# Rework of the closing norm: the last feature's squares, the spread of the reciprocal roots and the final y stores

A Trainium2 kernel in raw Bass, reviewed for correctness before it was run.

## The reference

~~~python
import math
import jax, jax.numpy as jnp
from jax import lax
import numpy as np
D_MODEL = 1024
BATCH = 1
SEQ = 512
DEPTH = 1
DEC_BATCH = 1
DEC_SEQ = 64
PAST_LEN = 512
CHUNK = 64
HEAD_DIM = 64
A_HEADS = 8
A_KV_HEADS = 2
A_GROUP = A_HEADS // A_KV_HEADS
WINDOW = 128
WIN_CHUNKS = WINDOW // CHUNK
B_HEADS = 4
D_FF = 2816
ROPE_THETA = 10000.0
RMS_EPS = 1e-6
Q_BLOCK = 128
A_Q_COLS = A_HEADS * HEAD_DIM
A_KV_COLS = A_KV_HEADS * HEAD_DIM
B_QK_COLS = 2 * B_HEADS * HEAD_DIM
B_V_COLS = B_HEADS * 2 * HEAD_DIM
IN_COLS = A_Q_COLS + 2 * A_KV_COLS + 2 * B_QK_COLS + B_V_COLS
MIX_WIDTH = A_Q_COLS + B_V_COLS
SCALE = HEAD_DIM ** -0.5
NEG = -1e30
kernel_name = "hybrid_swa_sink_diff_attn_macaron_step"
def rmsnorm(x, g):
    xf = x.astype(jnp.float32)
    y = xf * lax.rsqrt(jnp.mean(xf * xf, axis=-1, keepdims=True) + RMS_EPS)
    return (y * g.astype(jnp.float32)).astype(x.dtype)
def swiglu(x, wg, wu, wd):
    return (jax.nn.silu(x @ wg) * (x @ wu)) @ wd
def rope(x, pos):
    half = HEAD_DIM // 2
    inv = ROPE_THETA ** (-jnp.arange(half, dtype=jnp.float32) / half)
    ang = pos.astype(jnp.float32)[:, None] * inv[None, :]
    cos, sin = jnp.cos(ang)[:, None, :], jnp.sin(ang)[:, None, :]
    xf = x.astype(jnp.float32)
    x1, x2 = xf[..., :half], xf[..., half:]
    return jnp.concatenate([x1 * cos - x2 * sin, x2 * cos + x1 * sin], axis=-1).astype(x.dtype)
def sink_softmax(s, sink):
    m = jnp.maximum(jnp.max(s, axis=-1, keepdims=True), sink)
    p = jnp.exp(s - m)
    return p / (jnp.sum(p, axis=-1, keepdims=True) + jnp.exp(sink - m))
def swa_prompt(q, k, v, sinks):
    b, s = q.shape[:2]
    nc = s // CHUNK
    qc = q.reshape(b, nc, CHUNK, A_KV_HEADS, A_GROUP, HEAD_DIM)
    def band(t):
        tc = t.reshape(b, nc, CHUNK, A_KV_HEADS, HEAD_DIM)
        tp = jnp.pad(tc, ((0, 0), (WIN_CHUNKS, 0), (0, 0), (0, 0), (0, 0)))
        return jnp.concatenate([tp[:, j:j + nc] for j in range(WIN_CHUNKS + 1)], axis=2)
    kb, vb = band(k), band(v)
    key_chunk = jnp.arange(nc)[:, None] - WIN_CHUNKS + jnp.arange(WIN_CHUNKS + 1)[None, :]
    valid = jnp.repeat(key_chunk >= 0, CHUNK, axis=1)
    sc = jnp.einsum('bcqkgd,bcskd->bckgqs', qc, kb, preferred_element_type=jnp.float32) * SCALE
    sc = jnp.where(valid[None, :, None, None, None, :], sc, NEG)
    p = sink_softmax(sc, sinks.astype(jnp.float32).reshape(1, 1, A_KV_HEADS, A_GROUP, 1, 1))
    o = jnp.einsum('bckgqs,bcskd->bcqkgd', p.astype(v.dtype), vb)
    return o.reshape(b, s, A_Q_COLS)
def swa_sample(q, k_all, v_all, sinks):
    b, t = q.shape[:2]
    sc = jnp.einsum('btkgd,bskd->bkgts', q, k_all, preferred_element_type=jnp.float32) * SCALE
    p = sink_softmax(sc, sinks.astype(jnp.float32).reshape(1, A_KV_HEADS, A_GROUP, 1, 1))
    o = jnp.einsum('bkgts,bskd->btkgd', p.astype(v_all.dtype), v_all)
    return o.reshape(b, t, A_Q_COLS)
def diff_weights(sc, lam):
    p = jax.nn.softmax(sc, axis=-1)
    p = p.reshape(p.shape[0], B_HEADS, 2, p.shape[2], p.shape[3])
    return p[:, :, 0] - lam * p[:, :, 1]
def diff_prompt(q, k, v, lam):
    b, s = q.shape[:2]
    nq = s // Q_BLOCK
    qb = q.reshape(b, nq, Q_BLOCK, 2 * B_HEADS, HEAD_DIM).transpose(1, 0, 2, 3, 4)
    key_chunk = jnp.arange(s) // CHUNK
    def one_block(args):
        qblk, i = args
        q_chunk = (i * Q_BLOCK + jnp.arange(Q_BLOCK)) // CHUNK
        sc = jnp.einsum('bqnd,bsnd->bnqs', qblk, k, preferred_element_type=jnp.float32) * SCALE
        sc = jnp.where(key_chunk[None, :] <= q_chunk[:, None], sc, NEG)
        a = diff_weights(sc, lam)
        return jnp.einsum('bhqs,bshe->bqhe', a.astype(v.dtype), v)
    o = lax.map(one_block, (qb, jnp.arange(nq)))
    return o.transpose(1, 0, 2, 3, 4).reshape(b, s, B_HEADS, 2 * HEAD_DIM)
def diff_sample(q, k_all, v_all, lam):
    sc = jnp.einsum('btnd,bsnd->bnts', q, k_all, preferred_element_type=jnp.float32) * SCALE
    a = diff_weights(sc, lam)
    return jnp.einsum('bhts,bshe->bthe', a.astype(v_all.dtype), v_all)
def layer(x, pos, cache, lp, lam_init):
    (g_ffn1, w1g, w1u, w1d, g_mix, w_in, sinks, lq1, lk1, lq2, lk2,
     g_subln, w_out, g_ffn2, w2g, w2u, w2d) = lp
    b, s = x.shape[:2]
    h = x + 0.5 * swiglu(rmsnorm(x, g_ffn1), w1g, w1u, w1d)
    u = rmsnorm(h, g_mix)
    proj = u @ w_in
    cuts = [int(c) for c in np.cumsum([A_Q_COLS, A_KV_COLS, A_KV_COLS, B_QK_COLS, B_QK_COLS])]
    qa, ka, va, qb, kb, vb = jnp.split(proj, cuts, axis=-1)
    qa = rope(qa.reshape(b, s, A_HEADS, HEAD_DIM), pos).reshape(b, s, A_KV_HEADS, A_GROUP, HEAD_DIM)
    ka = rope(ka.reshape(b, s, A_KV_HEADS, HEAD_DIM), pos)
    va = va.reshape(b, s, A_KV_HEADS, HEAD_DIM)
    qb = rope(qb.reshape(b, s, 2 * B_HEADS, HEAD_DIM), pos)
    kb = rope(kb.reshape(b, s, 2 * B_HEADS, HEAD_DIM), pos)
    vb = vb.reshape(b, s, B_HEADS, 2 * HEAD_DIM)
    lq1f, lk1f = lq1.astype(jnp.float32), lk1.astype(jnp.float32)
    lq2f, lk2f = lq2.astype(jnp.float32), lk2.astype(jnp.float32)
    lam = jnp.exp(jnp.sum(lq1f * lk1f)) - jnp.exp(jnp.sum(lq2f * lk2f)) + lam_init
    if cache is None:
        oa = swa_prompt(qa, ka, va, sinks)
        ob = diff_prompt(qb, kb, vb, lam)
        keep = min(WINDOW, s)
        new = (ka[:, s - keep:], va[:, s - keep:], kb, vb)
    else:
        ca_k, ca_v, cb_k, cb_v = cache
        keep = ca_k.shape[1]
        ka_all = jnp.concatenate([ca_k, ka], axis=1)
        va_all = jnp.concatenate([ca_v, va], axis=1)
        oa = swa_sample(qa, ka_all, va_all, sinks)
        ob = diff_sample(qb, jnp.concatenate([cb_k, kb], axis=1), jnp.concatenate([cb_v, vb], axis=1), lam)
        new = (ka_all[:, -keep:], va_all[:, -keep:], kb, vb)
    ob = (rmsnorm(ob, g_subln) * (1.0 - lam_init)).reshape(b, s, B_V_COLS)
    h = h + jnp.concatenate([oa, ob], axis=-1) @ w_out
    h = h + 0.5 * swiglu(rmsnorm(h, g_ffn2), w2g, w2u, w2d)
    return h, new
def setup_inputs(seed: int = 0) -> dict:
    key = jax.random.key(seed)
    ks = jax.random.split(key, 24)
    nrm = jax.random.normal
    a_cache = min(WINDOW, PAST_LEN)
    return {
        "x_prompt": nrm(ks[0], (BATCH, SEQ, D_MODEL), jnp.float32),
        "x_sample": nrm(ks[1], (DEC_BATCH, DEC_SEQ, D_MODEL), jnp.float32),
        "cache_a_k": nrm(ks[2], (DEPTH, DEC_BATCH, a_cache, A_KV_HEADS, HEAD_DIM), jnp.float32),
        "cache_a_v": nrm(ks[3], (DEPTH, DEC_BATCH, a_cache, A_KV_HEADS, HEAD_DIM), jnp.float32),
        "cache_b_k": nrm(ks[4], (DEPTH, DEC_BATCH, PAST_LEN, 2 * B_HEADS, HEAD_DIM), jnp.float32),
        "cache_b_v": nrm(ks[5], (DEPTH, DEC_BATCH, PAST_LEN, B_HEADS, 2 * HEAD_DIM), jnp.float32),
        "ffn1_norm": 1.0 + 0.02 * nrm(ks[6], (DEPTH, D_MODEL), jnp.float32),
        "ffn1_w_gate": nrm(ks[7], (DEPTH, D_MODEL, D_FF), jnp.float32) * D_MODEL ** -0.5,
        "ffn1_w_up": nrm(ks[8], (DEPTH, D_MODEL, D_FF), jnp.float32) * D_MODEL ** -0.5,
        "ffn1_w_down": nrm(ks[9], (DEPTH, D_FF, D_MODEL), jnp.float32) * D_FF ** -0.5,
        "mix_norm": 1.0 + 0.02 * nrm(ks[10], (DEPTH, D_MODEL), jnp.float32),
        "w_in": nrm(ks[11], (DEPTH, D_MODEL, IN_COLS), jnp.float32) * D_MODEL ** -0.5,
        "attn_sinks": 0.5 * nrm(ks[12], (DEPTH, A_HEADS), jnp.float32),
        "lambda_q1": 0.1 * nrm(ks[13], (DEPTH, HEAD_DIM), jnp.float32),
        "lambda_k1": 0.1 * nrm(ks[14], (DEPTH, HEAD_DIM), jnp.float32),
        "lambda_q2": 0.1 * nrm(ks[15], (DEPTH, HEAD_DIM), jnp.float32),
        "lambda_k2": 0.1 * nrm(ks[16], (DEPTH, HEAD_DIM), jnp.float32),
        "subln_norm": 1.0 + 0.02 * nrm(ks[17], (DEPTH, 2 * HEAD_DIM), jnp.float32),
        "w_out": nrm(ks[18], (DEPTH, MIX_WIDTH, D_MODEL), jnp.float32) * MIX_WIDTH ** -0.5,
        "ffn2_norm": 1.0 + 0.02 * nrm(ks[19], (DEPTH, D_MODEL), jnp.float32),
        "ffn2_w_gate": nrm(ks[20], (DEPTH, D_MODEL, D_FF), jnp.float32) * D_MODEL ** -0.5,
        "ffn2_w_up": nrm(ks[21], (DEPTH, D_MODEL, D_FF), jnp.float32) * D_MODEL ** -0.5,
        "ffn2_w_down": nrm(ks[22], (DEPTH, D_FF, D_MODEL), jnp.float32) * D_FF ** -0.5,
        "final_norm": 1.0 + 0.02 * nrm(ks[23], (D_MODEL,), jnp.float32),
    }
def reference(x_prompt, x_sample, cache_a_k, cache_a_v, cache_b_k, cache_b_v,
              ffn1_norm, ffn1_w_gate, ffn1_w_up, ffn1_w_down, mix_norm, w_in, attn_sinks,
              lambda_q1, lambda_k1, lambda_q2, lambda_k2, subln_norm, w_out,
              ffn2_norm, ffn2_w_gate, ffn2_w_up, ffn2_w_down, final_norm):
    past = cache_b_k.shape[2]
    pos_p = jnp.arange(x_prompt.shape[1])
    pos_s = past + jnp.arange(x_sample.shape[1])
    hp, hs = x_prompt, x_sample
    new_p, new_s = [], []
    for l in range(DEPTH):
        lp = (ffn1_norm[l], ffn1_w_gate[l], ffn1_w_up[l], ffn1_w_down[l], mix_norm[l], w_in[l],
              attn_sinks[l], lambda_q1[l], lambda_k1[l], lambda_q2[l], lambda_k2[l], subln_norm[l],
              w_out[l], ffn2_norm[l], ffn2_w_gate[l], ffn2_w_up[l], ffn2_w_down[l])
        lam_init = 0.8 - 0.6 * math.exp(-0.3 * l)
        hp, sp = layer(hp, pos_p, None, lp, lam_init)
        hs, ss = layer(hs, pos_s, (cache_a_k[l], cache_a_v[l], cache_b_k[l], cache_b_v[l]), lp, lam_init)
        new_p.append(sp)
        new_s.append(ss)
    y_prompt = rmsnorm(hp, final_norm)
    y_sample = rmsnorm(hs, final_norm)
    new_a_k_prompt = jnp.stack([t[0] for t in new_p])
    new_a_v_prompt = jnp.stack([t[1] for t in new_p])
    new_b_k_prompt = jnp.stack([t[2] for t in new_p])
    new_b_v_prompt = jnp.stack([t[3] for t in new_p])
    new_a_k_sample = jnp.stack([t[0] for t in new_s])
    new_a_v_sample = jnp.stack([t[1] for t in new_s])
    new_b_k_sample = jnp.stack([t[2] for t in new_s])
    new_b_v_sample = jnp.stack([t[3] for t in new_s])
    return (y_prompt, y_sample, new_a_k_prompt, new_a_v_prompt, new_b_k_prompt, new_b_v_prompt,
            new_a_k_sample, new_a_v_sample, new_b_k_sample, new_b_v_sample)
_drawn_inputs = setup_inputs
def setup_inputs(seed=0):
    import zlib
    import numpy as np
    out = dict(_drawn_inputs(seed))
    spreads = {}
    factors = {'ffn1_norm': 5.35,
     'mix_norm': 2.901,
     'attn_sinks': 64.0,
     'lambda_k1': 3.125,
     'lambda_k2': 2.813,
     'subln_norm': 40.203,
     'ffn2_norm': 23.699,
     'final_norm': 24.406,
     'cache_b_k': 8.0,
     'cache_b_v': 8.0}
    for name, (base, spread) in spreads.items():
        noise = np.random.default_rng([zlib.crc32(name.encode()), seed]).standard_normal(out[name].shape)
        drawn = base * np.exp(spread * noise) if base else spread * noise
        out[name] = __import__('jax').numpy.asarray(drawn.astype(out[name].dtype))
    for name, factor in factors.items():
        out[name] = (out[name] * factor).astype(out[name].dtype)
    return out
~~~

## The kernel before

This version passed the check below.

Parts that the change does not touch are left out, as marked.

~~~python
import concourse.bass as bass
import numpy as np
from concourse import mybir
from contextlib import ExitStack
FP32 = mybir.dt.float32
FP32R = mybir.dt.float32r
ALU = mybir.AluOpType
ACT = mybir.ActivationFunctionType
AX = mybir.AxisListType
P = 128
D_MODEL, D_FF = 1024, 2816
SEQ, DEC = 512, 64
TOK = SEQ + DEC
HALF = TOK // 2
HALF_TILES = -(-HALF // 128)
CHUNK, HEAD = 64, 64
PAST, A_PAST = 512, 128
KD = D_MODEL // P
KF = D_FF // P
PLAIN = 5
PAIRED = 8
TAIL_FROM = 2 * PAIRED
TAIL = KF - TAIL_FROM
KH = KD // 2
PAIRS = 4
B_HEADS = 4
SEQ_TILES = SEQ // P
TOK_TILES = SEQ_TILES + 1
V_COLS = 640
V_HALF = V_COLS // 2
V_K = KD // 2
RAW_SLOTS, BIG_SLOTS = 3, 2
RAW_SMALL, RAW_BIG = 1280, 1536
RAW_WIDTH = 4608
PART = KH * P
PARTS = 7
H_TILES = PAIRED // 2 * PARTS // 2
X_AT = H_TILES - KD
EPS = 1e-6
NEG = -1e30
SCALE = HEAD ** -0.5
LAM_INIT = 0.2
BANK = 512
TILES = ["ka", "qa0", "qa1", "qa2", "qa3"] + [f"{n}b{h}" for h in range(B_HEADS) for n in "kq"]
LEAD = 2
FILL_START = (3, 3)
FILL = ((0, 1), (1, 3), (0, 0), (3, 1), (0, 3), (2, 0), (1, 0), (1, 0), (1, 0), (1, 3), (1, 1), (1, 0), (1, 0), (1, 1), (5, 0), (3, 0), (1, 0), (4, 0), (0, 0), (4, 1), (0, 3), (0, 5), (3, 0), (0, 4), (3, 1), (0, 3), (0, 5), (5, 0), (0, 1), (2, 3), (1, 2), (0, 2), (4, 0), (0, 0), (3, 1), (0, 2), (1, 1), (2, 2), (4, 0), (2, 14))
ACT_SPLITS = (0, 3, 0, 2, 1, 2, 3, 2, 0, 2, 1, 0, 0, 1, 3, 4)
DVE_SPLITS = (1, 8, 7, 9, 0, 9, 3, 3, 2, 4, 6, 0, 9, 6, 4, 8)
ACT_ROOTS = (1, 0, 0, 0)
DVE_ROOTS = (1, 0, 1, 0)
ROOT_ROUNDS = (1, 1, 1, 4)
HEAD_ROUNDS = (2, 5, 3, 6)
EARLY_FIRST = 2
SCORES_FIRST = (5, 15, 16, 19, 24, 27, 29)
V_BLOCKS = 4
PERIODS = [("st", f) for f in range(PLAIN, PAIRED + 1)] + [("sd", 0, e) for e in range(KH)]
PERIODS += [("st", f) for f in range(PAIRED + 1, TAIL_FROM + 1)] + [("sd", 1, e) for e in range(KH)]
PERIODS += [("st", f) for f in range(TAIL_FROM + 1, KF)] + [("sd", 2, e) for e in range(KH - 1)]
N_PERIODS = len(PERIODS)
PERIOD_AT = {k: p for p, k in enumerate(PERIODS)}
BRIDGE = PERIOD_AT[("sd", 2, 0)]
SDS = sum(k[0] == "sd" for k in PERIODS)
ORDER = [KD - 2] + list(range(KD - 2)) + [KD - 1]
FINISHED = {BRIDGE: (0,), BRIDGE + 1: (1, 2), BRIDGE + 2: (3, 4)}
DOWN_SPLIT = 4
LATE = 2048
# ... lines 68 to 71 left out
FIRST_TILES = 2
FIRST_BLOCKS = [("qk", b) for b in range(FIRST_TILES)] + [("v", c) for c in range(V_BLOCKS)]
# ... lines 74 to 119 left out
LOAD, GROUP, UNIT, LANDING, ROOM = make_counts()
# ... lines 121 to 124 left out
H_EVENTS = [("B", 1), ("A", 1), ("A", 3), ("B", 3)]
# ... lines 126 to 134 left out
SPLIT_X, SPLIT_Y, SPLIT_Z = 0, 2176, 1024
SPLIT_LAST = 2560
GENERIC = FIRST_BLOCKS + [("qk", b) for b in range(FIRST_TILES, len(TILES))]
GENERIC += [(half, p) for half in ("oa", "ob") for p in range(KH)] + [("gu", 1, 0, 0), ("gu", 1, 0, 1), ("gu", 1, 1, 0)]
THREE_FROM = len(FIRST_BLOCKS)
# ... lines 140 to 163 left out
FILLERS = [(b, k) for b in range(len(TILES) + KH) for k in range(KD)]
LAST_FILLER = len(TILES) + KH
OA_FROM, OB_FROM = len(TILES) * KD, len(FILLERS)
# ... lines 167 to 171 left out
WARM_UP = 30
SPREAD_AT = 2
Y_GP = 2
# ... lines 175 to 237 left out
UNITS, ROUNDS, EVENTS = make_schedule()
# ... lines 239 to 267 left out
ACT_EVENTS = with_roots(with_splits(ACT_SPLITS), ACT_ROOTS)
DVE_EVENTS = with_roots(with_splits(DVE_SPLITS), DVE_ROOTS)
# ... lines 270 to 272 left out
def hybrid_step(nc, a, o):
    stack = ExitStack()
    with stack:
        def sb(name, shape, dt=FP32, where=stack):
            return where.enter_context(nc.sbuf_tensor(name, shape, dt))
        def sem(name):
            return stack.enter_context(nc.semaphore(name))
# ... lines 280 to 282 left out
        w_lo = sb("w_lo", [P, PARTS * PART], FP32R)
        rrow = sb("rrow", [P, TOK])
        side = sb("side", [P, 8, HALF])
        ones = sb("ones", [P, P])
        ident = sb("ident", [P, P])
        r_col = sb("r_col", [P, 2, 8])
        eps = sb("eps", [P, 1])
        gains = sb("gains", [P, 4, KD])
        with ExitStack() as ffn_mem:
# ... lines 292 to 296 left out
            gate = sb("gate", [P, TOK], FP32, ffn_mem)
        sq, ssq, h_even, up = (side[:, 2 * n:2 * n + 2, :].rearrange("p t n -> p (t n)") for n in range(4))
        pair_hi, pair_lo = (h.rearrange("p s (t n) -> p (s t) n", t=2) for h in (h_hi, h_lo))
        snaps = comb[:, 1]
# ... lines 301 to 309 left out
        with ExitStack() as att_mem:
# ... lines 311 to 322 left out
            q_b = am("q_b", [P, 2, SEQ])
            probs_t = am("probs_t", [P, 2, BANK])
            o_b = am("o_b", [P, 2, TOK_TILES, P])
            sq_o = am("sq_o", [P, TOK_TILES, P])
            k_a = am("k_a", [P, SEQ])
            q_diag = am("q_diag", [P, 2, P])
            k_all_a = am("k_all_a", [P, A_PAST + DEC])
            v_past_a = am("v_past_a", [P, P])
            small = am("small", [P, 16 + 4 + 1 + 4 * HEAD])
            ident2 = am("ident2", [P, DEC])
            diag = am("diag", [P, DEC])
            st = am("st", [P, 2, 8, 4])
            ss_o = am("ss_o", [P, 5, 2, 8])
            lam = am("lam", [P, 27])
            mix_lo = am("mix_lo", [P, KD, TOK], FP32R)
        turned, rope_x = ssq, sq
        sink_p = small[:, 0:16].rearrange("p (t n) -> p t n", t=PAIRS)
        sink_s = small[:, 16:20]
        gsub = small[:, 20:21]
        lvec = small[:, 21:21 + 4 * HEAD].rearrange("p (n d) -> p n d", n=4)
        acc = stack.enter_context(nc.psum_tensor("acc", [P, 8, BANK], FP32))
        NORM_BANK, FINAL_BANK, SPREAD_BANK, COPY_BANK = 6, 0, 2, 4
        x_in = [sem(f"x_in{i}") for i in range(KD // 2)]
        gains_in = sem("gains_in")
        consts_in = sem("consts_in")
        ident_in = sem("ident_in")
        col_done = sem("col_done")
        diag_ready = sem("diag_ready")
        spread = sem("spread")
        cache_in = sem("cache_in")
        raw_in = [sem(f"raw_in{s}") for s in range(RAW_SLOTS + BIG_SLOTS)]
        down_in = sem("down_in")
        parts_in = [sem(f"parts_in{s}") for s in range(BIG_SLOTS)]
        raw_sum = [sem(f"raw_sum{s}") for s in range(BIG_SLOTS)]
        hi_ready = sem("hi_ready")
        split_ready = sem("split_ready")
        block_used = sem("block_used")
        sum_ready = sem("sum_ready")
        comb_ready = sem("comb_ready")
        chi_ready = sem("chi_ready")
        c_ready = sem("c_ready")
        snapped = sem("snapped")
        c21_out = sem("c21_out")
# ... lines 366 to 373 left out
        sq_ready = sem("sq_ready")
        ssq_added = sem("ssq_added")
        uhi_ready = sem("uhi_ready")
        u_ready = sem("u_ready")
# ... lines 378 to 430 left out
        T_BANK, O_BANK = 6, 7
        OUT_BANK = (2, 0, 4, 6, 0, 2, 4, 6)
        V_BANK = [2, 3, 0, 4, 5]
        V_SUM_BANK, TOK_SUM_BANK = 4, 2
        A_BANK, B_BANK, C_BANK = (0, 4), (1, 5), (2, 6)
        PRODUCTS = ((A_BANK, 0, B11), (C_BANK, 3, Q5), (A_BANK, 4, Q6), (B_BANK, 1, B21), (A_BANK, 5, Q7),
# ... lines 437 to 474 left out
        DOWN_BANK = (3, 7)
# ... lines 476 to 518 left out
        def _(sp):
# ... lines 520 to 554 left out
            for i in range(KD // 2):
                sp.dma_start(res[:, 2 * i:2 * i + 2, :], a["x"][:, 2 * i:2 * i + 2, :]).then_inc(x_in[i], 16)
                if i == 0:
                    load_gate_up(0, 0, 0)
# ... lines 559 to 588 left out
                    sp.dma_start(o["ak_s"], k_all_a[:, DEC:A_PAST + DEC]).then_inc(kv_stored, 16)
                    sp.dma_start(o["av_p"], v_new[:, SEQ_TILES - 1, 0:P]).then_inc(kv_stored, 16)
                    sp.dma_start(o["av_s"][0:DEC, :], v_past_a[DEC:A_PAST, :]).then_inc(kv_stored, 16)
                    sp.dma_start(o["av_s"][DEC:A_PAST, :], v_new[0:DEC, SEQ_TILES, 0:P]).then_inc(kv_stored, 16)
                    sp.dma_start(o["bv_p"], v_new[:, 0:SEQ_TILES, P:V_COLS]).then_inc(kv_stored, 16)
                    sp.dma_start(o["bv_s"], v_new[0:DEC, SEQ_TILES, P:V_COLS]).then_inc(kv_stored, 16)
                if b >= 8 and b % 2 == 0:
                    h = (b - 8) // 2
                    sp.wait_ge(rope_done, TILES.index(f"kb{h}") + 1)
                    sp.dma_start(o["bk_p"][h], k_b[:, h % 2, :]).then_inc(k_stored[h], 16)
            for i in range(2 * KH):
                load_block((("oa", "ob")[i // KH], i % KH), a["w_out"][i], KD * P)
                if i == 2:
                    sp.wait_ge(rope_done, len(TILES))
                    h = B_HEADS - 1
                    sp.dma_start(o["bk_p"][h], k_b[:, h % 2, :]).then_inc(k_stored[h], 16)
                    sp.dma_start(o["bk_s"], k_all_b[:, :, PAST:PAST + DEC]).then_inc(bs_stored, 16)
            load_ffn(1)
            for t in range(2):
                tok = slice(t * HALF, (t + 1) * HALF)
                for d in range(Y_GP, KD, 2):
                    sp.wait_ge(y_ready, (KD - Y_GP) * t + d - Y_GP + 2)
                    sp.dma_start(o["y"][:, d:d + 2, tok], res[:, d:d + 2, tok]).then_inc(y_stored, 16)
                    if d == KD - 4:
                        sp.wait_ge(y_gp, Y_GP * (t + 1))
                        sp.dma_start(o["y"][:, 0:Y_GP, tok], res[:, 0:Y_GP, tok]).then_inc(y_stored, 16)
            sp.wait_ge(y_stored, 16 * 2 * (1 + (KD - Y_GP) // 2))
            sp.wait_ge(kv_stored, KV_STORES)
            sp.wait_ge(bs_stored, 16)
            for h in range(B_HEADS):
                sp.wait_ge(k_stored[h], 16)
        @block.tensor
        def _(pe):
            def block_ready(key):
                pe.wait_ge(split_ready, GROUP[key] + 1)
            def feature_products(bank, base, k_in_block, hi, lo, k, first, last, token_halves=(0, 1)):
                col = base + k_in_block * P
                for n, (w_part, x_part) in enumerate(((w_hi, hi), (w_hi, lo), (w_lo, hi))):
                    for t in token_halves:
                        m = nc.tensor.matmul(acc[:, bank + t, 0:HALF], w_part[:, col:col + P],
                                             x_part[:, k, t * HALF:(t + 1) * HALF],
                                             start=first and n == 0, stop=last and n == 2)
                return m
            def token_sums(norm, bank):
                pe.wait_ge(ssq_added, KD * (norm + 1))
                for tt in range(TOK_TILES):
                    n_tok = P if tt < SEQ_TILES else DEC
                    m = nc.tensor.matmul(acc[0:n_tok, bank, tt:tt + 1], ssq[:, tt * P:tt * P + n_tok], ones[:, 0:1],
                                         start=True, stop=True)
                m.then_inc(sum_done, 1)
            def spread_roots(norm, bank):
                pe.wait_ge(diag_ready, norm + 1)
                for t in range(2):
                    m = nc.tensor.matmul(acc[:, bank + t, 0:HALF], ones[:], sq[:, t * HALF:(t + 1) * HALF],
                                         start=True, stop=True)
                m.then_inc(spread, 1)
            def gate_up_block(ffn, f, part, steps=range(KD)):
                key = ("gu", ffn, f, part)
# ... lines 647 to 655 left out
                for k in steps:
                    if f == 0 and part == 0:
                        pe.wait_ge(u_ready, norms_u(2 * ffn) + k + 1)
                    if f == 0 and (part, k) == (1, KD - 2 + (ffn == 0)):
                        token_sums(2 * ffn, NORM_BANK)
                    if f == 1 and part == 0 and k == SPREAD_AT:
                        spread_roots(2 * ffn, NORM_BANK)
                    m = feature_products(bank, split_base(key), k, h_hi, h_lo, X_AT + k, k == 0, k == KD - 1)
                    if f == PLAIN - 1 and part == 1 and k == 0:
# ... lines 665 to 681 left out
            def period_products(ffn, p):
                key = period_key(ffn, p)
                group, snaps = GROUP[key], 4 * (N_PERIODS * ffn + p)
                for n, (banks, c, slot) in enumerate(PRODUCTS):
# ... lines 686 to 689 left out
                    for k in range(k_tiles(p)):
# ... lines 691 to 705 left out
                        for e, (w_part, x_part) in enumerate(((w_hi, x_hi), (w_hi, x_lo), (w_lo, x_hi))):
                            m = nc.tensor.matmul(acc[:, banks[side_of(p)], 0:HALF], w_part[:, col:col + P],
                                                 x_part, start=n in (P1, P5, P2) and k == 0 and e == 0,
                                                 stop=k == k_tiles(p) - 1 and e == 2, skip_group_check=True)
                    m.then_inc(block_used, 1)
            def down_products(ffn, d, k, token_halves=(0, 1)):
# ... lines 712 to 714 left out
                for n, (w_part, x_part) in enumerate(((hi, pair_hi), (hi, pair_lo), (lo, pair_hi))):
                    for t in token_halves:
                        at = pair_slot(f, B21) + t if f % 2 else pair_slot(f, B11) + t
                        m = nc.tensor.matmul(acc[:, DOWN_BANK[t], 0:HALF], w_part[:, col:col + P], x_part[:, at, :],
                                             start=k == 0 and n == 0, stop=k == TAIL - 1 and n == 2)
                return m
# ... lines 721 to 747 left out
                            wait_down(1, KD - 1, k)
                        elif k == TAIL - 2:
                            final_sums(0)
                        m = down_products(1, KD - 1, k, (t,))
                    m.then_inc(last_half, 1)
                final_spread(0)
                final_sums(1)
                final_spread(1)
            def wait_sds(ffn_no):
                pe.wait_ge(d_first, SDS * (ffn_no + 1))
                pe.wait_ge(d_second, SDS * (ffn_no + 1))
            def final_sums(t):
                if t == 0:
                    wait_sds(1)
                    pe.wait_ge(ssq_added, KD * 4 - 1)
                pe.wait_ge(last_sq, t + 1)
                for tt in range(HALF_TILES):
                    n_tok = min(P, HALF - tt * P)
                    tok = slice(t * HALF + tt * P, t * HALF + tt * P + n_tok)
                    nc.tensor.matmul(acc[0:n_tok, FINAL_BANK + t, tt:tt + 1], ssq[:, tok], ones[:, 0:1],
                                     start=True, stop=False)
                    m = nc.tensor.matmul(acc[0:n_tok, FINAL_BANK + t, tt:tt + 1], sq[:, tok], ones[:, 0:1],
                                         start=False, stop=True)
                m.then_inc(sum_done, 1)
            def final_spread(t):
                pe.wait_ge(diag_ready, 4 + t)
                for bank in (COPY_BANK, SPREAD_BANK):
                    m = nc.tensor.matmul(acc[:, bank + t, 0:HALF], ones[:], sq[:, t * HALF:(t + 1) * HALF],
                                         start=True, stop=True)
                    m.then_inc(spread, 1)
            pe.wait_ge(set_up, 1)
            for _ in range(WARM_UP):
                nc.tensor.matmul(acc[:, NORM_BANK, 0:P], ones[:], ones[:], start=True, stop=True)
            ffn(0)
            down_block(0, KD - 1)
            def tile_step(b, k):
                if k == 0:
                    block_ready(("qk", b))
                    if b == 1:
                        pe.wait_ge(res_ready, DOWNS)
                    elif b == 2:
                        pe.wait_ge(v_out, TOK_TILES + V_BANK.index(0) + 1)
                    elif b > 2:
                        pe.wait_ge(x_out, b)
                if b == 0:
                    pe.wait_ge(u_ready, norms_u(1) + k + 1)
                    if k == 0:
                        wait_sds(0)
                d = ORDER[k] if b == 0 else k
                m = feature_products(tile_bank(b), split_base(("qk", b)), d, u_hi, u_lo, d, k == 0, k == KD - 1)
                if k == KD - 1:
# ... lines 799 to 806 left out
            for c in range(2):
                for kc in range(2):
                    key = ("v", 2 * c + kc)
                    block_ready(key)
                    for tt in range(TOK_TILES):
                        n_tok = P if tt < SEQ_TILES else DEC
                        if kc == 0:
                            if c == 1:
# ... lines 815 to 819 left out
                        for k in range(V_K):
                            kg = V_K * kc + k
                            tok = slice(tt * P, tt * P + n_tok)
                            for n, (x_part, w_part) in enumerate(((u_hi, w_hi), (u_hi, w_lo), (u_lo, w_hi))):
                                m = nc.tensor.matmul(
                                    acc[0:n_tok, V_BANK[tt], 0:V_HALF], x_part[:, kg, tok],
                                    w_part[:, split_base(key) + k * V_HALF:split_base(key) + (k + 1) * V_HALF],
                                    start=kg == 0 and n == 0, stop=kg == KD - 1 and n == 2)
# ... lines 828 to 994 left out
        def _(act):
            def hi_cols(cols, src, key, n_used):
                act.wait_ge(raw_in[LANDING[key][0]], LANDING[key][1])
                if n_used:
                    act.wait_ge(block_used, n_used)
                nc.scalar.activation(cols, src, ACT.Copy).then_inc(hi_ready, 1)
            def hi_block(key):
                base, width = split_base(key), block_width(key)
# ... lines 1003 to 1007 left out
            def hi_loaded_sums(ffn, p):
                slot, count = LANDING[period_key(ffn, p)]
                act.wait_ge(raw_sum[slot - RAW_SLOTS], count)
                act.wait_ge(block_used, former_used(ffn, p, P7))
                nc.scalar.activation(parts_of(w_hi, P5, P7 - P5, p), loaded_of(ffn, p), ACT.Copy).then_inc(hi_ready, 1)
            def hi_sums(ffn, p):
                act.wait_ge(sum_ready, 2 * (N_PERIODS * ffn + p) + 2)
                act.wait_ge(block_used, former_used(ffn, p, P3))
                nc.scalar.activation(parts_of(w_hi, P6, P3 - P6, p), w_sum[:, :, 0:width(p)], ACT.Copy).then_inc(hi_ready, 1)
            def hi_a1(ffn, p):
                hi_cols(parts_of(w_hi, P1, P2 - P1, p), raw_of(ffn, p)[:, 1:3, :], period_key(ffn, p),
# ... lines 1019 to 1022 left out
            def hi_down(ffn, d, part):
                act.wait_ge(down_in, 32 * (2 * ffn + d - (KD - 2) + 1))
                act.wait_ge(block_used, UNIT[("st", ffn, KF - 1)] + ((DOWN_SPLIT, TAIL)[part] if d == KD - 2 else PARTS))
                nc.scalar.activation(down_cols(down_halves(d)[0], d, part), down_src(part), ACT.Copy).then_inc(hi_ready, 1)
            def square(d):
                if d >= 2:
                    act.wait_ge(ssq_added, d - 1)
                nc.scalar.activation((sq, up)[d % 2][:], res[:, d, :], ACT.Square).then_inc(sq_ready, 1)
            def rms(norm, bank):
                act.wait_ge(sum_done, norm + 1)
# ... lines 1033 to 1036 left out
            def row_of_roots(norm, bank):
                act.wait_ge(spread, norm + 1)
                nc.scalar.activation(rrow[:, :].rearrange("p (t n) -> p t n", t=2), acc[:, bank:bank + 2, 0:HALF],
                                     ACT.Copy).then_inc(r_ready, 1)
            def u_hi_part(norm, d):
                nc.scalar.activation((u_hi[:, d, :] if norm == 1 else h_hi[:, X_AT + d, :]), res[:, d, :], ACT.Copy,
# ... lines 1043 to 1058 left out
            def pair_hi_b(ffn_no, f):
# ... lines 1060 to 1064 left out
                at = pair_slot(f, B21)
                nc.scalar.activation(pair_hi[:, at:at + 2, :], side[:, 6:8, :], ACT.Copy).then_inc(hhi_ready, 1)
            def pair_hi_a(ffn_no, f):
                act.wait_ge(q_ready, KF // 2 * ffn_no + f // 2 + 1)
                at, n = pair_slot(f, Q5), a_parts(f)
                nc.scalar.activation(pair_hi[:, at:at + n, :], side[:, 0:n, :], ACT.Copy).then_inc(hhi_ready, 1)
            def pair_hi_e(ffn_no, f):
                act.wait_ge(h_full, KF * ffn_no + f + 1)
                at = pair_slot(f, B11)
                nc.scalar.activation(pair_hi[:, at:at + 2, :], side[:, 4:6, :], ACT.Copy).then_inc(hhi_ready, 1)
            def comb_hi(ffn_no, j):
                act.wait_ge(comb_ready, KH * ffn_no + j + 1)
                b = comb[:, j % 2]
                nc.scalar.activation(c_hi[:, j, 0, :], b[:, 0, :], ACT.Copy)
                nc.scalar.activation(c_hi[:, j, 1:PARTS, :], b[:, 2:PARTS + 1, :], ACT.Copy).then_inc(chi_ready, 1)
            def plain_gate_up(ffn_no, f):
                if f == 0:
# ... lines 1082 to 1196 left out
            def residual_next(norm, d, count):
                act.wait_ge(res_ready, count + d + 1)
                act.wait_ge(ssq_added, KD * norm + d)
                u_hi_part(norm, d)
                nc.scalar.activation(sq[:], res[:, d, :], ACT.Square).then_inc(sq_ready, 1)
            def wait_finished(ffn_no, i):
                d = ORDER[i]
# ... lines 1204 to 1215 left out
            def next_square(ffn_no, i):
# ... lines 1217 to 1220 left out
                else:
                    act.wait_ge(ssq_added, KD * norm + i - 1)
                nc.scalar.activation((sq, h_even)[i % 2], res[:, ORDER[i], :], ACT.Square).then_inc(sq_ready, 1)
            def ffn(ffn_no):
                for f in range(PLAIN):
# ... lines 1226 to 1243 left out
            for c in range(2):
                for kc in range(2):
# ... lines 1246 to 1252 left out
                    if kc == 1:
                        for tt in range(TOK_TILES):
# ... lines 1255 to 1261 left out
                            nc.scalar.activation(v_new[0:n_tok, tt, c * V_HALF:(c + 1) * V_HALF],
                                                 acc[0:n_tok, V_BANK[tt], 0:V_HALF], ACT.Copy,
                                                 scale=r_col[0:n_tok, 1, tt:tt + 1]).then_inc(v_out, 1)
            def exps(n):
                kind, t, i = UNITS[n]
# ... lines 1267 to 1311 left out
            def outputs(r):
# ... lines 1313 to 1316 left out
                if kind[0] == "B":
                    act.wait_ge(o_done, r + 1)
                    if kind == "Bs":
                        if t >= 2:
                            act.wait_ge(ob_turned, t - 1)
                        nc.scalar.activation(o_b[0:DEC, t % 2, SEQ_TILES, :], acc[0:DEC, O_BANK, 0:P],
                                             ACT.Copy).then_inc(o_copied, 1)
                    else:
                        nc.scalar.activation(o_b[:, t % 2, 0:SEQ_TILES, :],
                                             acc[:, O_BANK, :].rearrange("p (t n) -> p t n", t=SEQ_TILES),
                                             ACT.Copy).then_inc(o_copied, 1)
                    act.wait_ge(o_copied, copy_count[n])
                    if t:
                        act.wait_ge(ss_ready, t)
                    rows, tt = (slice(0, DEC), slice(SEQ_TILES, TOK_TILES)) if kind == "Bs" else \
                               (slice(0, P), slice(0, SEQ_TILES))
                    nc.scalar.activation(sq_o[rows, tt, :], o_b[rows, t % 2, tt, :],
                                         ACT.Square).then_inc(o_squared, 1)
            def root(n):
                h = UNITS[n][1]
# ... lines 1337 to 1342 left out
            def mix_hi_b(n):
# ... lines 1344 to 1346 left out
                bank = pair(n)
                nc.scalar.activation(mix_hi[:, PAIRS + h, 0:SEQ], acc[:, bank, :], ACT.Copy, scale=lam[:, 6:7])
                nc.scalar.activation(mix_hi[:, PAIRS + h, SEQ:TOK], acc[:, bank + 1, 0:DEC], ACT.Copy,
                                     scale=lam[:, 6:7]).then_inc(mixhi_ready, 1)
            for event in ACT_EVENTS:
                if event[0] == "W":
                    hi_block(GENERIC[V_BLOCKS + event[1]])
                elif event[0] == "S":
                    exps(event[1])
                elif event[0] == "T":
                    copy_turned(event[1])
                elif event[0] == "O":
                    outputs(event[1])
                elif event[0] == "R":
                    root(event[1])
                elif event[0] == "L":
                    mix_hi_b(event[1])
            act.wait_ge(kv_stored, KV_STORES)
            for d in range(KD):
                if d % 2 == 0 and d:
                    hi_block(two_on(("ob", d // 2)))
                residual_next(2, d, DOWNS)
            ffn(1)
            for d in range(Y_GP):
                nc.scalar.activation((gate, up)[d][:], res[:, d, :], ACT.Copy,
                                     scale=gains[:, 3, d:d + 1]).then_inc(y_scaled, 1)
            for t in range(2):
                tok = slice(t * HALF, (t + 1) * HALF)
                act.wait_ge(res_ready, DOWNS_BEFORE[1] + DOWNS + t)
                if t == 0:
                    act.wait_ge(ssq_added, 4 * KD - 1)
                nc.scalar.activation(sq[:, tok], res[:, KD - 1, tok], ACT.Square).then_inc(last_sq, 1)
                act.wait_ge(sum_done, SUMS_BEFORE[3] + 1 + t)
                full = HALF_TILES - 1
                nc.scalar.activation(r_col[:, 0, 0:full], acc[:, FINAL_BANK + t, 0:full], ACT.Sqrt,
                                     scale=1.0 / D_MODEL, bias=eps[:, 0:1])
                left = HALF - full * P
                nc.scalar.activation(r_col[0:left, 0, full:full + 1], acc[0:left, FINAL_BANK + t, full:full + 1],
                                     ACT.Sqrt, scale=1.0 / D_MODEL, bias=eps[0:left, 0:1]).then_inc(rms_done, 1)
                act.wait_ge(spread, 4 + 2 * t)
                nc.scalar.activation(rrow[:, tok], acc[:, COPY_BANK + t, 0:HALF], ACT.Copy).then_inc(final_r, 1)
        @block.vector
        def _(dve):
            chain = [0]
            def then(ins):
                chain[0] += 1
                ins.then_inc(dv, 1)
                dve.wait_ge(dv, chain[0])
            def lo_cols(cols, src, hi, group):
                dve.wait_ge(hi_ready, group + 1)
                return nc.vector.tensor_tensor(cols, src, hi.bitcast(FP32), ALU.subtract).then_inc(split_ready, 1)
            def lo_block(key):
                base, width = split_base(key), block_width(key)
                lo_cols(w_lo[:, base:base + width], raw[:, raw_at(key):raw_at(key) + width],
                        w_hi[:, base:base + width], GROUP[key])
            def lo_a1(ffn, p):
                lo_cols(parts_of(w_lo, P1, P2 - P1, p), raw_of(ffn, p)[:, 1:3, :], parts_of(w_hi, P1, P2 - P1, p),
                        GROUP[period_key(ffn, p)])
            def lo_loaded_sums(ffn, p):
                lo_cols(parts_of(w_lo, P5, P7 - P5, p), loaded_of(ffn, p), parts_of(w_hi, P5, P7 - P5, p),
                        GROUP[period_key(ffn, p)] + 1)
            def lo_sums(ffn, p):
# ... lines 1409 to 1430 left out
            def u_lo_part(norm, d):
                hi, lo = (u_hi[:, d, :], u_lo[:, d, :]) if norm == 1 else (h_hi[:, X_AT + d, :], h_lo[:, X_AT + d, :])
                nc.vector.scalar_tensor_tensor(out=lo, in0=res[:, d, :], scalar=gains[:, norm, d:d + 1],
                                               in1=hi.bitcast(FP32), op0=ALU.mult,
                                               op1=ALU.subtract).then_inc(u_ready, 1)
            nc.vector.memset(ones[:], 1.0).then_inc(set_up, 1)
            nc.vector.memset(eps[:], EPS).then_inc(set_up, 1)
            nc.vector.memset(r_col[:], 1.0).then_inc(set_up, 1)
# ... lines 1439 to 1444 left out
            dve.wait_ge(sq_ready, 2)
            nc.vector.tensor_tensor(ssq[:], sq[:], up[:], ALU.add).then_inc(ssq_added, 2)
            for d in range(2, KD):
                dve.wait_ge(sq_ready, d + 1)
                dve.wait_ge(ssq_added, d)
                nc.vector.tensor_tensor(ssq[:], ssq[:], (sq, up)[d % 2][:], ALU.add).then_inc(ssq_added, 1)
            def halves(t):
                return t.rearrange("p (t n) -> p t n", t=2)
# ... lines 1453 to 1872 left out
            for d in range(KD):
# ... lines 1874 to 1879 left out
                bank = OUT_BANK[d]
                nc.vector.tensor_tensor(halves(res[:, d, :]), acc[:, bank:bank + 2, 0:HALF], halves(res[:, d, :]),
                                        ALU.add).then_inc(res_ready, 1)
                next_u(2, d)
# ... lines 1884 to 1887 left out
            def last_output(t):
                tok = slice(t * HALF, (t + 1) * HALF)
                dve.wait_ge(last_half, t + 1)
                nc.vector.scalar_tensor_tensor(out=res[:, KD - 1, tok], in0=acc[:, DOWN_BANK[t], 0:HALF], scalar=0.5,
                                               in1=res[:, KD - 1, tok], op0=ALU.mult, op1=ALU.add).then_inc(res_ready, 1)
            def last_roots(t):
                full = HALF_TILES - 1
                left = HALF - full * P
                dve.wait_ge(rms_done, NORMS_BEFORE[1] + 2 + t)
                nc.vector.reciprocal(r_col[:, 1, 0:full], r_col[:, 0, 0:full]).then_inc(col_done, 1)
                nc.vector.reciprocal(r_col[0:left, 1, full:full + 1], r_col[0:left, 0, full:full + 1]).then_inc(col_done, 1)
                dve.wait_ge(col_done, 2 * (4 + t))
                for tt in range(HALF_TILES):
                    n_tok = min(P, HALF - tt * P)
                    at = t * HALF + tt * P
                    m = nc.vector.tensor_scalar(sq[:, at:at + n_tok], ident[:, 0:n_tok], r_col[:, 1, tt:tt + 1], None, ALU.mult)
                m.then_inc(diag_ready, 1)
            def scaled(t, d):
                tok = slice(t * HALF, (t + 1) * HALF)
                nc.vector.scalar_tensor_tensor(out=res[:, d, tok], in0=res[:, d, tok], scalar=gains[:, 3, d:d + 1],
                                               in1=acc[:, SPREAD_BANK + t, 0:HALF], op0=ALU.mult,
                                               op1=ALU.mult).then_inc(y_ready, 1)
            last_output(0)
            last_roots(0)
            last_output(1)
            dve.wait_ge(spread, 5)
            dve.wait_ge(res_ready, DOWNS_BEFORE[1] + DOWNS + 1)
            for d in range(Y_GP, KD - 2):
                scaled(0, d)
            last_roots(1)
            for d in range(KD - 2, KD):
                scaled(0, d)
            dve.wait_ge(spread, 7)
            for d in range(Y_GP, KD):
                scaled(1, d)
        @block.gpsimd
        def _(gp):
            steps = [0]
            def then(ins):
                steps[0] += 1
                ins.then_inc(gp_step, 1)
                gp.wait_ge(gp_step, steps[0])
            def clear_sums(norm):
                nc.gpsimd.memset(ssq[:], 0.0).then_inc(ssq_zero, 1)
                gp.wait_ge(ssq_zero, norm)
            def sums(norm):
                gp.wait_ge(sum_done, SUMS_BEFORE[norm])
                if norm != 2:
                    gp.wait_ge(h_ready, h_count(norm // 2, "A", KF - 1))
                clear_sums(norm)
                for d in range(KD - 1 if norm == 3 else KD):
                    gp.wait_ge(sq_ready, KD * norm + d + 1)
                    gp.wait_ge(ssq_added, KD * norm + d)
                    square = h_even if norm != 2 and d % 2 else sq
                    nc.gpsimd.tensor_tensor(ssq[:], ssq[:], square, ALU.add).then_inc(ssq_added, 1)
            def add_weights(ffn):
                for p in range(N_PERIODS):
# ... lines 1945 to 1956 left out
            for c in range(2):
                nc.gpsimd.tensor_tensor(trig[:, c, :], trig[:, c, :], rrow[:], ALU.mult).then_inc(trig_ready, 1)
            gp.wait_ge(trig_ready, 2)
            gp.wait_ge(zeroed, 1)
# ... lines 1961 to 1997 left out
            sums(3)
            gp.wait_ge(y_scaled, Y_GP)
            for part in range(2):
                gp.wait_ge(final_r, part + 1)
                tok = slice(part * HALF, (part + 1) * HALF)
                for d in range(Y_GP):
                    nc.gpsimd.tensor_tensor(res[:, d, tok], (gate, up)[d][:, tok], rrow[:, tok],
                                            ALU.mult).then_inc(y_gp, 1)
KV_STORES = 16 * 7
ONE_LATER = tuple(f for f in range(PLAIN, KF - 1, 2) if f not in (PAIRED - 1, TAIL_FROM - 1))
def a_parts(f):
    return 4 if f == KF - 1 else 6 if f > TAIL_FROM else 5
NORMS_BEFORE = (0, 2)
SUMS_BEFORE = (0, 1, 2, 3)
DOWNS = 2
DOWNS_BEFORE = (0, DOWNS + KD)
last_round = {u: r for r, (u, _) in enumerate(ROUNDS)}
units_bs = [n for n, u in enumerate(UNITS) if u[0] == "Bs"]
HEAD_ORDER = np.concatenate([np.arange(0, 16), np.arange(32, 48), np.arange(16, 32), np.arange(48, 64)])
def kernel(**inputs):
# ... lines 2018 to 2064 left out
    dims = np.tile(HEAD_ORDER, 2)
# ... lines 2066 to 2069 left out
    sink_s = np.concatenate([np.tile(sinks[0:4], (HEAD, 1)), np.tile(sinks[4:8], (HEAD, 1))], axis=0)
    lam = np.concatenate([x[n][0] for n in ("lambda_q1", "lambda_k1", "lambda_q2", "lambda_k2")])[None]
    small = np.concatenate([np.tile(sink_p, (P, 1)), sink_s, x["subln_norm"][0][:, None], np.tile(lam, (P, 1))], axis=1)
# ... lines 2073 to 2093 left out
    a = {k: nc.dram_tensor(f"in_{k}", v.shape, mybir.dt.from_np(v.dtype), kind="ExternalInput").ap()
         for k, v in arrays.items()}
    o = {k: nc.dram_tensor(f"out_{k}", s, FP32, kind="ExternalOutput").ap() for k, s in outs.items()}
# ... lines 2097 to 2112 left out
~~~

## The change

The tail of the kernel is shortened. The last feature's square goes into `rrow` instead of `sq`, so ScalarE need not wait for GpSimd's running sum before it squares. The roots are spread by one matmul per token half into `SPREAD_BANK + t`. That bank feeds VectorE's scaling and ScalarE's copy for GpSimd, and ScalarE's steps are reordered so that the second half's square comes early. The last two features of the second half are stored one by one, so the first of them leaves sooner.

~~~diff
--- before.py
+++ after.py
@@ -340,9 +340,9 @@
         sink_s = small[:, 16:20]
         gsub = small[:, 20:21]
         lvec = small[:, 21:21 + 4 * HEAD].rearrange("p (n d) -> p n d", n=4)
         acc = stack.enter_context(nc.psum_tensor("acc", [P, 8, BANK], FP32))
-        NORM_BANK, FINAL_BANK, SPREAD_BANK, COPY_BANK = 6, 0, 2, 4
+        NORM_BANK, FINAL_BANK, SPREAD_BANK = 6, 0, 2
         x_in = [sem(f"x_in{i}") for i in range(KD // 2)]
         gains_in = sem("gains_in")
         consts_in = sem("consts_in")
         ident_in = sem("ident_in")
@@ -606,14 +606,19 @@
             load_ffn(1)
             for t in range(2):
                 tok = slice(t * HALF, (t + 1) * HALF)
                 for d in range(Y_GP, KD, 2):
+                    if t and d == KD - 2:
+                        for e in range(d, KD):
+                            sp.wait_ge(y_ready, (KD - Y_GP) * t + e - Y_GP + 1)
+                            sp.dma_start(o["y"][:, e, tok], res[:, e, tok]).then_inc(y_stored, 16)
+                        continue
                     sp.wait_ge(y_ready, (KD - Y_GP) * t + d - Y_GP + 2)
                     sp.dma_start(o["y"][:, d:d + 2, tok], res[:, d:d + 2, tok]).then_inc(y_stored, 16)
                     if d == KD - 4:
                         sp.wait_ge(y_gp, Y_GP * (t + 1))
                         sp.dma_start(o["y"][:, 0:Y_GP, tok], res[:, 0:Y_GP, tok]).then_inc(y_stored, 16)
-            sp.wait_ge(y_stored, 16 * 2 * (1 + (KD - Y_GP) // 2))
+            sp.wait_ge(y_stored, 16 * (1 + 2 * (1 + (KD - Y_GP) // 2)))
             sp.wait_ge(kv_stored, KV_STORES)
             sp.wait_ge(bs_stored, 16)
             for h in range(B_HEADS):
                 sp.wait_ge(k_stored[h], 16)
@@ -765,17 +770,15 @@
                     n_tok = min(P, HALF - tt * P)
                     tok = slice(t * HALF + tt * P, t * HALF + tt * P + n_tok)
                     nc.tensor.matmul(acc[0:n_tok, FINAL_BANK + t, tt:tt + 1], ssq[:, tok], ones[:, 0:1],
                                      start=True, stop=False)
-                    m = nc.tensor.matmul(acc[0:n_tok, FINAL_BANK + t, tt:tt + 1], sq[:, tok], ones[:, 0:1],
+                    m = nc.tensor.matmul(acc[0:n_tok, FINAL_BANK + t, tt:tt + 1], rrow[:, tok], ones[:, 0:1],
                                          start=False, stop=True)
                 m.then_inc(sum_done, 1)
             def final_spread(t):
                 pe.wait_ge(diag_ready, 4 + t)
-                for bank in (COPY_BANK, SPREAD_BANK):
-                    m = nc.tensor.matmul(acc[:, bank + t, 0:HALF], ones[:], sq[:, t * HALF:(t + 1) * HALF],
-                                         start=True, stop=True)
-                    m.then_inc(spread, 1)
+                nc.tensor.matmul(acc[:, SPREAD_BANK + t, 0:HALF], ones[:], sq[:, t * HALF:(t + 1) * HALF],
+                                 start=True, stop=True).then_inc(spread, 1)
             pe.wait_ge(set_up, 1)
             for _ in range(WARM_UP):
                 nc.tensor.matmul(acc[:, NORM_BANK, 0:P], ones[:], ones[:], start=True, stop=True)
             ffn(0)
@@ -1369,23 +1372,30 @@
             ffn(1)
             for d in range(Y_GP):
                 nc.scalar.activation((gate, up)[d][:], res[:, d, :], ACT.Copy,
                                      scale=gains[:, 3, d:d + 1]).then_inc(y_scaled, 1)
-            for t in range(2):
+            def last_square(t):
                 tok = slice(t * HALF, (t + 1) * HALF)
                 act.wait_ge(res_ready, DOWNS_BEFORE[1] + DOWNS + t)
-                if t == 0:
-                    act.wait_ge(ssq_added, 4 * KD - 1)
-                nc.scalar.activation(sq[:, tok], res[:, KD - 1, tok], ACT.Square).then_inc(last_sq, 1)
+                nc.scalar.activation(rrow[:, tok], res[:, KD - 1, tok], ACT.Square).then_inc(last_sq, 1)
+            def last_rms(t):
                 act.wait_ge(sum_done, SUMS_BEFORE[3] + 1 + t)
                 full = HALF_TILES - 1
                 nc.scalar.activation(r_col[:, 0, 0:full], acc[:, FINAL_BANK + t, 0:full], ACT.Sqrt,
                                      scale=1.0 / D_MODEL, bias=eps[:, 0:1])
                 left = HALF - full * P
                 nc.scalar.activation(r_col[0:left, 0, full:full + 1], acc[0:left, FINAL_BANK + t, full:full + 1],
                                      ACT.Sqrt, scale=1.0 / D_MODEL, bias=eps[0:left, 0:1]).then_inc(rms_done, 1)
-                act.wait_ge(spread, 4 + 2 * t)
-                nc.scalar.activation(rrow[:, tok], acc[:, COPY_BANK + t, 0:HALF], ACT.Copy).then_inc(final_r, 1)
+            def last_row(t):
+                tok = slice(t * HALF, (t + 1) * HALF)
+                act.wait_ge(spread, 4 + t)
+                nc.scalar.activation(rrow[:, tok], acc[:, SPREAD_BANK + t, 0:HALF], ACT.Copy).then_inc(final_r, 1)
+            last_square(0)
+            last_rms(0)
+            last_square(1)
+            last_row(0)
+            last_rms(1)
+            last_row(1)
         @block.vector
         def _(dve):
             chain = [0]
             def then(ins):
@@ -1909,16 +1919,16 @@
                                                op1=ALU.mult).then_inc(y_ready, 1)
             last_output(0)
             last_roots(0)
             last_output(1)
-            dve.wait_ge(spread, 5)
+            dve.wait_ge(spread, 4)
             dve.wait_ge(res_ready, DOWNS_BEFORE[1] + DOWNS + 1)
             for d in range(Y_GP, KD - 2):
                 scaled(0, d)
             last_roots(1)
             for d in range(KD - 2, KD):
                 scaled(0, d)
-            dve.wait_ge(spread, 7)
+            dve.wait_ge(spread, 5)
             for d in range(Y_GP, KD):
                 scaled(1, d)
         @block.gpsimd
         def _(gp):
~~~

## The check

The check is the build for the chip, then a run in the instruction-level simulator with its race detector on. The run must end, and the outputs must be finite and agree with the reference within bounds. The ways it can end:

A. it passes
B. a data race: two accesses to the same memory (SBUF, PSUM or DRAM) that nothing orders, a PSUM bank conflict among them
C. a semaphore race: a wait that different increments can meet, or an increment or clear that is not ordered with a wait and can change what the wait sees
D. deadlock or hang: instructions wait on each other for ever, whether the build finds the cycle, the simulator stops, or the run times out
E. NaN or inf turns up in an output or on the way
F. wrong values: finite, but they differ from the reference by more than the check allows
G. a read of memory that was never written or still holds another tile's data, or an access out of bounds
H. the build refuses the kernel: no space, an operand or instruction that the hardware rules do not allow, or a check of the builder such as low-precision accumulation
I. the chip stops the program with an error

## The review, before the run

**PSUM banks of the spread (highest risk).** Before the change `final_spread` wrote the same product twice. `COPY_BANK + t` (4, 5) was read only by ScalarE and `SPREAD_BANK + t` (2, 3) only by VectorE. Now both engines read banks 2 and 3 over all 128 partitions and columns 0:288.

For t = 0, ScalarE runs `act.wait_ge(spread, 4 + t)` and copies `acc[:, SPREAD_BANK + t, 0:HALF]`. VectorE runs `dve.wait_ge(spread, 4)` and starts four `scaled(0, d)` on the same bank.

The same increment frees both engines, and nothing orders `last_row(0)` against `scaled(0, 2..5)`. VectorE's other wait, `res_ready` at 13, is raised by its own `last_output(1)`. ScalarE does one 288-column square first, while VectorE has four 288-column PSUM reads to do, so the copy falls among them.

For t = 1 it is tighter. `last_row(1)` and the six `scaled(1, d)` both start from `spread` reaching 5, with ScalarE idle until then.

Both accesses are reads, so no bytes are at stake. However, the Trainium skill's PSUM page counts a ScalarE read against a VectorE read of one bank and quadrant as a collision. The removed duplicate matmul kept the two engines apart. Whether the race detector treats two unordered reads as a bank conflict is the open question.

**`spread` counts.** Three increments come from the earlier norms, then one per half gives 4 and 5. ScalarE waits for 4 and 5, and so does VectorE. Consistent.

**`rrow` reuse.** `last_square(t)` waits for `res_ready` 12 + t, raised by `last_output(t)` after `last_half`. That comes after every period's products and so after the last use of the old row. PE reads `rrow[:, tok]` after `last_sq` t + 1. `last_row(t)` overwrites it only after `sum_done` and after `spread`, which PE issues later than those sums. GpSimd reads it after `final_r`. `last_square(1)` touches only the other 288 columns. Safe.

**`sq` reuse.** The dropped `ssq_added` wait protected ScalarE's write of `sq`, which no longer exists. VectorE's diagonal write is still behind GpSimd's reads: PE waits `ssq_added` for 31 (8 + 8 + 8 + 7), then `sum_done`, then `rms_done`. The three slices, 128 + 128 + 32, fill all 288 columns. Safe.

**Deadlock.** PE runs `final_sums(0)` inside the second half's products, which needs `last_square(0)`, ScalarE's first step. `last_rms(0)` frees `last_roots(0)`, and `last_output(1)` then raises `res_ready` to 13. `last_square(1)` frees `final_sums(1)`. `final_spread(0)` comes before that sum in PE order, so `last_row(0)` cannot block it. `last_rms(1)` frees `last_roots(1)` and then spread 5. No cycle.

**`r_col`.** `last_rms(1)` overwrites columns that VectorE inverted for half 0. It follows `sum_done` 5, which follows `final_spread(0)` and `diag_ready` 4. Safe.

**Other bank writes.** `SPREAD_BANK + 1` equals `DOWN_BANK[0]` = 3. `last_output(0)` read it before raising `res_ready` 12, which the second spread depends on. Safe and unchanged.

**Stores.** For t = 1 and features 6 and 7 the waits are 6 + 6 - 2 + 1 = 11 and 12, matching the fifth and sixth `scaled(1, d)`. The `d == KD - 4` branch runs at d = 4, so the `continue` skips nothing. There are 4 + 5 = 9 DMAs, and the wait is 16 × 9 = 144. Both sides of the new stores are [128, 288].

**Numerics and dtypes.** `rrow` is FP32 like `sq`, the sums and spread are unchanged, and every column is written before PE reads it.

The place that deserves the least trust is the pair `last_row(t)` on ScalarE and `scaled(t, d)` on VectorE, sharing `SPREAD_BANK + t` with no order between them.

A 0.33, B 0.59, C 0.01, D 0.02, E 0.01, F 0.01, G 0.01, H 0.01, I 0.01

Forecast: B

## The result

The version failed with a data race.

~~~text
PsumBankConflict: PSUM bank conflict (core 0): DVE READ(acc) and the earlier Activation READ(acc) both use PSUM bank 2, partitions 0-31, and nothing orders them: the earlier instruction is Activation instruction #888 and engine DVE is only synchronized with Activation instructions through #886. Two engines may not access one 2048-byte PSUM bank within the same 32-partition quadrant at the same time, reads included and whether or not their bytes overlap (here partitions 0-127 on Activation and 0-127 on DVE): the bank is one single-ported RAM per partition and the hardware does not arbitrate. On trn2 the NEFF runs to completion and NRT reports TRAINIUM_NC_ERROR_TYPE_PSUM_COLLISION (NRT_EXEC_COMPLETED_WITH_ERR, code 1004), a colliding read can return corrupted data and a colliding Activation or DVE write is mostly dropped; measured for every pairing of a PE write, an Activation read or write and a DVE read or write in one block, clean across quadrants and across banks. Order the two with a semaphore wait, or put them on different banks. (neuron-cc's scheduler fences such pairs, in a pass concourse does not run; Tile serializes the accesses to each PSUM bank.)
Prior Instruction I-11318 : ACT Activation wait:S[spread]>=4 out=[dt.float32@rrow_set:[[576, 128], [1, 288]]] in=[dt.float32@acc_set+1024:[[4096, 128], [1, 288]], 0, 1, 0] func=ActivationFunctionType.Copy  update:S[final_r]++1
Current Instruction I-14079 : DVE TensorScalarPtr wait:S[res_ready]>=13 out=[dt.float32@res_set+1152:[[4608, 128], [1, 288]]] in=[dt.float32@res_set+1152:[[4608, 128], [1, 288]], dt.float32@gains_set+26:[[32, 128], [1, 1]], dt.float32@acc_set+1024:[[4096, 128], [1, 288]]] op0=AluOpType.mult reverse0=False op1=AluOpType.mult reverse1=False apply_transpose=False is_tensor_scalar_addr=False is_scalar_tensor_tensor=True is_tensor_tensor_scan=False negate_second_output=False  update:S[y_ready]++1
~~~

## The repair

A later version passed the same check. Against the failing version:

~~~diff
--- before.py
+++ after.py
@@ -1909,31 +1909,31 @@
                 dve.wait_ge(col_done, 2 * (4 + t))
                 for tt in range(HALF_TILES):
                     n_tok = min(P, HALF - tt * P)
                     at = t * HALF + tt * P
                     m = nc.vector.tensor_scalar(sq[:, at:at + n_tok], ident[:, 0:n_tok], r_col[:, 1, tt:tt + 1], None, ALU.mult)
                 m.then_inc(diag_ready, 1)
             def scaled(t, d):
                 tok = slice(t * HALF, (t + 1) * HALF)
                 nc.vector.scalar_tensor_tensor(out=res[:, d, tok], in0=res[:, d, tok], scalar=gains[:, 3, d:d + 1],
-                                               in1=acc[:, SPREAD_BANK + t, 0:HALF], op0=ALU.mult,
+                                               in1=rrow[:, tok], op0=ALU.mult,
                                                op1=ALU.mult).then_inc(y_ready, 1)
             last_output(0)
             last_roots(0)
             last_output(1)
-            dve.wait_ge(spread, 4)
+            dve.wait_ge(final_r, 1)
             dve.wait_ge(res_ready, DOWNS_BEFORE[1] + DOWNS + 1)
             for d in range(Y_GP, KD - 2):
                 scaled(0, d)
             last_roots(1)
             for d in range(KD - 2, KD):
                 scaled(0, d)
-            dve.wait_ge(spread, 5)
+            dve.wait_ge(final_r, 2)
             for d in range(Y_GP, KD):
                 scaled(1, d)
         @block.gpsimd
         def _(gp):
             steps = [0]
             def then(ins):
                 steps[0] += 1
                 ins.then_inc(gp_step, 1)
                 gp.wait_ge(gp_step, steps[0])
~~~

## Which parts matter

Each of these was run through the same check:

- only the part of the repair at lines 1918 to 1918 (from `in1=acc[:, SPREAD_BANK + t, 0:HALF], op0=ALU.mult,`) of the failing version: failed with a data race ("RaceCondition: Single-core race (core 0) / READ(rrow) without proper synchronization with prior op WRITE(rrow) which is Activation instruction #888, but this READ is only synchronized with Activation instructions through #886. / Prior Instruction I-11318 : ACT Activation wait:S[spread]>=4 out=[dt.float32@rrow_set:[[576, 128], [1, 288]]] in=[dt.float32@acc_set+1024:[[4096, 128], [1, 288]], 0, 1, 0] func=ActivationFunctionType.Copy  update:S[final_r]++1")
- only the part of the repair at lines 1923 to 1923 (from `dve.wait_ge(spread, 4)`) of the failing version: failed with a data race ("PsumBankConflict: PSUM bank conflict (core 0): Activation READ(acc) and the earlier DVE READ(acc) both use PSUM bank 3, partitions 0-31, and nothing orders them: the earlier instruction is DVE instruction #1260 and engine Activation is only synchronized with DVE instructions through #1252. Two engines may not access one 2048-byte PSUM bank within the same 32-partition quadrant at the same time, reads included and whether or not their bytes overlap (here partitions 0-127 on DVE and 0-127 on Activation): the bank is one single-ported RAM per partition and ")
- only the part of the repair at lines 1930 to 1930 (from `dve.wait_ge(spread, 5)`) of the failing version: failed with a data race, as before
- the repair without its part at lines 1918 to 1918 (from `in1=acc[:, SPREAD_BANK + t, 0:HALF], op0=ALU.mult,`) of the failing version: passed the check
- the repair without its part at lines 1923 to 1923 (from `dve.wait_ge(spread, 4)`) of the failing version: failed with a data race ("RaceCondition: Single-core race (core 0) / READ(rrow) without proper synchronization with prior op WRITE(rrow) which is Activation instruction #888, but this READ is only synchronized with Activation instructions through #886. / Prior Instruction I-11318 : ACT Activation wait:S[spread]>=4 out=[dt.float32@rrow_set:[[576, 128], [1, 288]]] in=[dt.float32@acc_set+1024:[[4096, 128], [1, 288]], 0, 1, 0] func=ActivationFunctionType.Copy  update:S[final_r]++1")
- the repair without its part at lines 1930 to 1930 (from `dve.wait_ge(spread, 5)`) of the failing version: failed with a data race ("RaceCondition: Single-core race (core 0) / WRITE(rrow) without proper synchronization with prior op READ(rrow) which is DVE instruction #1260, but this WRITE is only synchronized with DVE instructions through #1252. / Prior Instruction I-14098 : DVE TensorScalarPtr out=[dt.float32@res_set+4320:[[4608, 128], [1, 288]]] in=[dt.float32@res_set+4320:[[4608, 128], [1, 288]], dt.float32@gains_set+31:[[32, 128], [1, 1]], dt.float32@rrow_set+288:[[576, 128], [1, 288]]] op0=AluOpType.mult reverse0=False op1=AluOpType.mult reverse1=False apply_transpose=False is_t")

## Why

The change makes one PSUM bank per token half serve two readers. Before it, `for bank in (COPY_BANK, SPREAD_BANK):` wrote the spread product twice. ScalarE copied from banks 4 and 5, and VectorE scaled from banks 2 and 3. After it, `final_spread` writes only `acc[:, SPREAD_BANK + t, 0:HALF]`. ScalarE's `last_row(t)` and VectorE's `scaled(t, d)` both read that bank, and both are released by the same increment of `spread`. For half 0 these are `act.wait_ge(spread, 4 + t)` and `dve.wait_ge(spread, 4)`. This orders PE's write before each reader, but neither reader against the other.

The message fits this by count. The Activation instruction writes `rrow_set` from offset 0 and reads `acc_set+1024`. With 512 columns per bank that is bank 2, so it is `last_row(0)`. The VectorE instruction writes `res_set+1152`, which is 2 × 576, and reads `gains_set+26`, which is 3 × 8 + 2. It is therefore `scaled(0, 2)`, the first trip of `range(Y_GP, KD - 2)`.

On ScalarE, the copy numbered 888 follows `last_square(1)`, one instruction, which follows the second Sqrt of `last_rms(0)`. That Sqrt is therefore 886, the instruction that raises `rms_done`. VectorE's newest knowledge of ScalarE is its `rms_done` wait in `last_roots(0)`, hence "through #886". Its other wait, `res_ready` at 13, is met by its own `last_output(1)` and says nothing of ScalarE.

Half 1 has the same fault. With only line 1923 repaired, the report moves to bank 3: Activation knows VectorE through #1252, while the read is #1260. After the last diagonal write of `last_roots(1)` come two `scaled(0, d)` and six `scaled(1, d)`, which makes eight instructions. So #1260 is `scaled(1, 7)`.

The cure is the pair of waits, `dve.wait_ge(final_r, 1)` and `dve.wait_ge(final_r, 2)`. `final_r` is raised by the ScalarE copy itself, so VectorE's reads start only after that half's copy has completed. The wait on `spread` becomes redundant, because ScalarE waited for it first. The repair without line 1918 passed, so these two waits suffice while VectorE still reads PSUM. That is real ordering and does not merely silence the checker. Each wait is needed. Line 1923 alone leaves bank 3 in conflict. Line 1930 alone still failed with a data race.

Line 1918, `in1=rrow[:, tok]`, is not needed for the check and does not cure it alone. It takes VectorE off the shared bank but makes it a reader of ScalarE's output, and that run failed on `READ(rrow)`. With it in place the waits guard `rrow` instead. Leaving out line 1923 or line 1930 then gives a race on `rrow`. Reading too early there could take the last feature's squares, which `rrow` holds until `last_row(t)` overwrites them.

The squares in `rrow`, the reordered ScalarE steps, ScalarE's new `spread` counts and the split stores stayed as they were in the passing version, so none of them had to change.

The runs do not show whether line 1918 makes the kernel faster. Restoring the second matmul into separate banks within this version was not run.

## On a chip

Yes, if the two reads overlap in time: the Trainium skill's PSUM page reports that a ScalarE read and a VectorE read of one bank and quadrant raise `PSUM_COLLISION` (status 1004) and that colliding reads mostly return wrong data. In the code both engines are released by the same increment of `spread`, so overlap is plausible, but no chip run of this kernel is shown.

## The review in hindsight

The review was right, and the deciding step was "The same increment frees both engines, and nothing orders `last_row(0)` against `scaled(0, 2..5)`". It also ruled out the one wait that might have looked like an order, `res_ready` at 13, by noting that VectorE raises it itself. It named half 1 as a second instance, which the run with only line 1923 confirmed on bank 3.

One detail went further than the evidence. The clause "so the copy falls among them" guessed at timing. The tool named the ScalarE copy as the earlier access and `scaled(0, 2)`, VectorE's first read, as the current one. The argument did not need that guess, because the absence of a semaphore path was enough.

The review also left a third of the weight on a pass, on the ground that unordered reads might not count. The rule it had cited puts reads against reads on the same footing as other pairs.

## What to carry to other kernels

When a change merges two PSUM copies into one, list every engine that now reads the bank and look for a semaphore path between each pair of readers; a shared wait on the producer is not such a path. Two reads by ScalarE and VectorE of one bank and quadrant need an order, exactly as a read and a write do. Chain the second reader on the first reader's completion, for every half or trip, and if it reads the first one's SBUF output instead, that same wait is still required.
